# A change to a kernel

A Trainium2 kernel in raw Bass. Each change is traced through the code before it is run; then its result is given, and at the end why.

## The inputs

From the reference program:

~~~python
D_MODEL = 1024
BATCH = 1
SEQ = 256
DEPTH = 1
DEC_BATCH = 8
DEC_SEQ = 8
PAST_LEN = 2048
PAGE_SIZE = 128
W_LRU = D_MODEL
N_LRU_BLOCKS = 8
LRU_BLOCK = W_LRU // N_LRU_BLOCKS
CONV_WIDTH = 4
LRU_C = 8.0
RWKV_HEAD = 64
N_RWKV_HEADS = D_MODEL // RWKV_HEAD
W_RWKV = N_RWKV_HEADS * RWKV_HEAD
LORA_W = 64
LORA_A = 64
LORA_G = 160
RWKV_COLS = 3 * W_RWKV + LORA_W + LORA_A + LORA_G
GN_EPS = 64e-5
IN_COLS = 2 * W_LRU + RWKV_COLS + 2 * D_MODEL
N_GROUPS = 4
EXPERTS_PER_GROUP = 8
N_EXPERTS = N_GROUPS * EXPERTS_PER_GROUP
D_EXPERT = 256
TOP_K_INNER = 2
NORM_EPS = 1e-6
kernel_name = 'hawk_rwkv7_hier_moe_step'
~~~

The reference program's inputs, by name, type and shape:

~~~text
x_prompt: float32 [1, 256, 1024]
x_sample: float32 [8, 8, 1024]
state_conv: float32 [1, 8, 3, 1024]
state_lru: float32 [1, 8, 1024]
state_shift: float32 [1, 8, 3360]
state_wkv: float32 [1, 8, 16, 64, 64]
norm1: float32 [1, 1024]
w_in: float32 [1, 1024, 7456]
conv_w: float32 [1, 4, 1024]
conv_b: float32 [1, 1024]
lru_wx: float32 [1, 8, 128, 128]
lru_bx: float32 [1, 1024]
lru_wa: float32 [1, 8, 128, 128]
lru_ba: float32 [1, 1024]
lru_a_param: float32 [1, 1024]
rwkv_mu: float32 [1, 3360]
rwkv_w0: float32 [1, 1024]
rwkv_w2: float32 [1, 64, 1024]
rwkv_a0: float32 [1, 1024]
rwkv_a2: float32 [1, 64, 1024]
rwkv_g2: float32 [1, 160, 1024]
rwkv_k_k: float32 [1, 1024]
rwkv_k_a: float32 [1, 1024]
rwkv_r_k: float32 [1, 16, 64]
rwkv_ln_w: float32 [1, 1024]
rwkv_ln_b: float32 [1, 1024]
w_out: float32 [1, 1024, 1024]
norm2: float32 [1, 1024]
router_group: float32 [1, 1024, 4]
router_group_b: float32 [1, 4]
router_expert: float32 [1, 1024, 32]
router_expert_b: float32 [1, 32]
exp_gate: float32 [1, 32, 1024, 256]
exp_up: float32 [1, 32, 1024, 256]
exp_down: float32 [1, 32, 256, 1024]
final_norm: float32 [1024]
~~~

## The kernel

This version passes the check below. Parts that the changes do not touch are left out, as marked.

~~~python
from contextlib import ExitStack
import concourse.bass as bass
from concourse import mybir
F32 = mybir.dt.float32
I32 = mybir.dt.int32
U32 = mybir.dt.uint32
ALU = mybir.AluOpType
ACT = mybir.ActivationFunctionType
AX = mybir.AxisListType
P = 128
D = 1024
KC = D // P
# ... lines 13 to 15 left out
N = NPROMPT + NSAMPLE
# ... lines 17 to 22 left out
RWKV = 3 * D + 64 + 64 + 160
# ... lines 24 to 27 left out
NG, NE_G, NE, DE = 4, 8, 32, 256
CAP = 64
NOV = (2 * N) // (CAP + 1)
QROWS = 512
RING = 6
EMPTY = 4096
COL = {"lx": 0, "ly": D, "r": 2 * D, "k": 3 * D, "v": 4 * D, "gl": 2 * D + RWKV, "gr": 3 * D + RWKV}
# ... lines 35 to 40 left out
        self.order, self.before = order, [x[1] for x in before]
# ... lines 42 to 52 left out
LAST = Products(OWN[:2] + [(f"rows{g}", "a") for g in range(6)] + OWN[2:3] + [("rows6", "a"), ("rows7", "a")] + OWN[3:], AHEAD.order)
# ... lines 54 to 60 left out
for _n, _w in (("ident", 128), ("misc", 4), ("blk", 128), ("blkmean", 128), ("maskp", 128), ("masks", 128), ("lev", 6 * 64),
               ("m0", N), ("m1", N), ("tri", 128), ("ones", 128), ("bm", 8), ("i64", 64), ("e64", 32), ("g4", 4), ("g8", 8),
               ("j9", NOV), ("j64", CAP), ("k64", NE + NOV + 1), ("half01", 1)):
# ... lines 64 to 67 left out
def make_consts():
# ... lines 69 to 74 left out
    put("ident", (r == q) * 1.0)
# ... lines 76 to 96 left out
    put("e64", np.tile(np.arange(NE) * CAP + 1, (P, 1)))
    put("g4", np.tile(NG - np.arange(NG), (P, 1)))
    put("g8", np.tile(NE_G - np.arange(NE_G), (P, 1)))
    put("j9", np.tile(np.arange(NOV), (P, 1)))
    put("misc", np.tile([[-0.5 * E_M05, GN_EPS, EPS, 1.0]], (P, 1)))
    put("j64", np.tile(np.arange(CAP) + 1, (P, 1)))
    put("k64", np.tile(np.arange(NE + NOV + 1) * CAP + 0.5, (P, 1)))
    put("half01", (r >= CAP) * 1.0)
    tok = np.arange(P)[:, None] + P * np.arange(3)[None]
    ids = (np.concatenate([tok, tok + QROWS], 1) - EMPTY).astype(np.float32)
    return c, ids
class Chain:
    def __init__(self, eng, sem, i=0, per=0, before=0):
        self.eng, self.sem, self.base, self.n = eng, sem, (i * per + before if per else 0), 0
    def go(self, ins):
        ins.then_inc(self.sem, 1)
        self.n += 1
    def wait(self):
        self.eng.wait_ge(self.sem, self.base + self.n)
    def step(self, ins):
        self.go(ins)
        self.wait()
# ... lines 119 to 121 left out
def hawk_rwkv7_moe(nc, a, o):
    ctx = ExitStack()
    with ctx:
        def sb(name, shape, dt=F32):
            return ctx.enter_context(nc.sbuf_tensor(name, shape, dt))
        sems = {}
        def S(name):
            if name not in sems:
                sems[name] = ctx.enter_context(nc.semaphore("s_" + name))
            return sems[name]
        bank = [ctx.enter_context(nc.psum_tensor(f"bank{j}", [P, 512], F32)) for j in range(8)]
# ... lines 133 to 135 left out
        ident, blk = C("ident"), C("blk")
# ... lines 137 to 142 left out
        n2 = sb("n2", [P, KC])
# ... lines 144 to 160 left out
        scratch2 = sb("scratch2", [P, 3 * D])
        xt = scratch2[:, :].rearrange("p (t d) -> p t d", t=3)
        scratch = sb("scratch", [P, 4096])
        xn = scratch[:, 0:3 * D].rearrange("p (t d) -> p t d", t=3)
        strows = scratch[0:32, 3 * D:4 * D]
# ... lines 166 to 216 left out
        def stacked(n, rows=slice(0, P), swap=0):
            c = bk_at + P * n + CH * swap
            return vecs[rows, c:c + P]
# ... lines 220 to 255 left out
        mflat = merged[:].rearrange("p k n -> p (k n)")
        wo = [wall[:, j * D:j * D + D] for j in range(7)] + [vecs[:, 8192:8192 + D]]
        x1 = wkv[:, 0:3 * D].rearrange("p (t d) -> p t d", t=3)
        xn2 = wkv[:, 3 * D:6 * D].rearrange("p (t d) -> p t d", t=3)
        x1h, xn2h = x1[:, 2, 0:512], xn2[:, 2, 0:512]
        ONE_HOT, ON_CHIP = 2, 2
        disp = wkv[:, 2560:2560 + 3 * ONE_HOT * CAP].rearrange("p (t e s) -> p t e s", t=3, e=ONE_HOT)
        fnh = scratch3[:, D:D + 512]
# ... lines 264 to 266 left out
        wdn = [scratch2[:, 0:2048], wall[:, 4096:6144], wkv[:, 3 * D:3 * D + 2048], xflat[:, 0:2048], None]
        dn_parts = {4: [wkv[:, 5 * D:6 * D], mflat[:, 2048:2560], xflat[:, 2048:2560]],
                    5: [wall[:, 6144:7168], wkv[:, 2560:3072], wkv[:, 6144:6656]]}
        def down(b, j, d):
            if b == RING:
                return once_dn[2 * j + d]
            if b < 4:
                return wdn[b][:, D * j + 512 * d:D * j + 512 * d + 512]
# ... lines 275 to 278 left out
            if b == RING:
                return once_gu[:, :, k, :] if k < KC - 1 else once_k7
            return shared[k // 4][:, 0:2048].rearrange("p (g k f) -> p g k f", g=2, k=4)[:, :, k % 4, :]
        once = sb("once", [P, 2 * (KC - 1) * DE])
        once_gu = once[:].rearrange("p (g k f) -> p g k f", g=2, k=KC - 1)
        spent = consts[:, CONST["blk"][0]:CONST["m1"][1]]
        once_k7 = spent[:, 0:512].rearrange("p (g f) -> p g f", g=2)
        once_dn = [spent[:, 512:1024], spent[:, 1024:1536], rtb[:], lasts[:, 0:512]]
        def buf(e):
            return e if e <= RING else (e - RING - 1) % RING
        def use(e):
            return 1 if e <= RING else (e - RING - 1) // RING + 2
        def held_by(e):
            return e - RING if use(e) > 2 else e - RING - 1
# ... lines 293 to 299 stand in the diff
        th, hh, hT = (vecs[:, 9216 + 128 * j:9344 + 128 * j] for j in range(3))
        ya = [wall[:, 0:3 * D].rearrange("p (t d) -> p t d", t=3), scratch[:, 0:3 * D].rearrange("p (t d) -> p t d", t=3)]
        late = consts[:, CONST["blk"][0]:CONST["m1"][1]]
        slotT = [late[:, 256 * t:256 * t + 256].rearrange("p (e c) -> p e c", e=ON_CHIP) for t in range(2)]
        slotT.append(late[:, 512:640].rearrange("p (e c) -> p e c", e=ON_CHIP))
        dup = late[:, 640:1408].rearrange("p (t e c) -> p t e c", t=3, e=ON_CHIP)
        fnb = consts[:, CONST["blk"][0] + 640:CONST["blk"][0] + 640 + D]
        gate2 = [vrows, vT]
        fb = [bank[j] for j in (0, 1, 2, 5, 4)]
        sl2, ge, ge2 = (sb(n, [P, 3 * ON_CHIP]).rearrange("p (t e) -> p t e", t=3) for n in ("sl2", "ge", "ge2"))
        rw = sb("rw", [P, KC, NG + NE])
        rb = sb("rb", [P, NG + NE])
        lg = sb("lg", [P, 3, NG + NE])
        r1 = sb("r1", [P, 3, 24])
        dg, cg, ohg = sb("dg", [P, 3, NG]), sb("cg", [P, 3, NG]), sb("ohg", [P, 3, NG])
        le, leg, cand = sb("le", [P, 3, NE_G, NG]), sb("leg", [P, 3, NE_G]), sb("cand", [P, 3, NE_G])
        oh = [sb("oh1", [P, 3, NE_G]), sb("oh2", [P, 3, NE_G])]
        OH = [wkv[:, 6656 + 96 * q:6752 + 96 * q].rearrange("p (t g e) -> p t g e", t=3, g=NG) for q in range(2)]
        Mk, slot = sb("Mk", [P, 3, NE]), sb("slot", [P, 3, NE])
        cnt, xe, incl, exb = (sb(n, [P, NE]) for n in ("cnt", "xe", "incl", "exb"))
        le9 = vecs[0:1, 8192:8192 + NOV * NE].rearrange("p (j e) -> p j e", j=NOV)
        ovf = sb("ovf", [1, 16])
        ovi = sb("ovi", [1, 16], I32)
        ids = sb("ids_sb", [P, 6])
        sl6, dv6 = sb("sl6", [P, 6]), sb("dv6", [P, 6])
# ... lines 325 to 332 stand in the diff
        yhalf = ybuf.rearrange("r (h f) -> (r h) f", h=2)
        assert at[0] <= 6848 and taken_to[0] <= 2080 and taken_to[1] <= 2144, (at, taken_to)
        block = ctx.enter_context(nc.Block())
        def vcol(name, i, j=0):
            return vT[:, bass.ds(i + (VEC[name] + j), 1)]
        def tpbank(L, name):
            return bank[L.bank(name)][:, 0:N]
        def tp_ready(eng, L, i, name):
            eng.wait_ge(S("tp"), L.made(i, name))
        def taken(eng, L, i, name):
            e, n = L.taken(i, L.names.index(name))
            eng.wait_ge(S("taken_" + e), n)
        def seq(ap, at, pad, a0, a1):
            return ap[:, at:at + NB * (pad + TB)].rearrange("p (b t) -> p b t", b=NB)[:, :, a0:a1]
# ... lines 347 to 359 left out
        def _(sp):
# ... lines 361 to 363 left out
            sp.dma_start(wbuf["lx"][:], w_in[:, :, 5 * D:5 * D + 128]).then_inc(S("w_lx"), 16)
            sp.dma_start(wbuf["ly"][:], w_in[:, :, 5 * D + 128:5 * D + 256]).then_inc(S("w_ly"), 16)
# ... lines 366 to 368 left out
            sp.dma_start(wbuf["gl"][:, :, 0:32], w_in[:, :, 5 * D + 256:5 * D + 288]).then_inc(S("w_gl"), 16)
# ... lines 370 to 373 left out
            def next_loads(i, p):
                if i is not None:
                    free(i, "za")
                for dst, src in small:
                    sp.dma_start(dst, src[:, bass.ds(p * P, P)]).then_inc(S("w2a2_in"), 16)
                if i is not None:
                    free(i, "lx")
                for n in ("r", "k", "v", "lx"):
                    src = w_in[:, :, bass.ds(p * P + COL[n], P)]
                    if i is None and n == "lx":
# ... lines 384 to 390 left out
            def own_loads(i, first):
                for n in ["ly", "gl", "gr"]:
                    src = w_in[:, :, bass.ds(i * P + COL[n], P)]
# ... lines 394 to 396 left out
                    if n == "ly":
                        if not first:
                            sp.wait_ge(S("s0t"), i)
                        for h in range(2):
                            for x in range(2):
                                src = heads[h, x, :, :, bass.ds(i, 1), :].rearrange("v b q k -> v b (q k)")
                                sp.dma_start(s0raw[at64(x), :, HEAD * h:HEAD * h + HEAD], src).then_inc(S("s0_in"), 16)
                for j, name in enumerate(("lru_wx", "lru_wa")):
                    src = a[name][0].rearrange("n d e -> d n e")[:, bass.ds(i, 1), :].rearrange("d n e -> d (n e)")
                    sp.dma_start(wxa[:, j, :], src).then_inc(S("wxa_in"), 16)
                for dst, src in lora:
                    src = src[:, bass.ds(i * P, P)]
# ... lines 409 to 417 left out
            def gu_src(name, e):
                return a[name][0].rearrange("e (p k) f -> p e (k f)", k=KC)[:, bass.ds(e, 1), :].rearrange("p e x -> p (e x)")
            def dn_src(e):
                return a["exp_down"][0].rearrange("e (j p) d -> p e j d", p=P)[:, bass.ds(e, 1)].rearrange("p e j d -> p (e j) d")
            def load_gu(b, e):
                for g, name in enumerate(("exp_gate", "exp_up")):
                    if b < 5:
                        sp.dma_start(wgu[b][:, g].rearrange("p k f -> p (k f)"), gu_src(name, e)).then_inc(S(f"ewg{b}"), 16)
                    else:
                        for x in range(2):
                            sp.dma_start(shared[x][:, D * g:D * g + D], gu_src(name, e)[:, D * x:D * x + D]).then_inc(S("ewg5"), 16)
# ... lines 429 to 445 left out
            def load_dn(b, e, parts=(0, 1, 2)):
                if b < 4:
                    sp.dma_start(wdn[b].rearrange("p (j d) -> p j d", j=2), dn_src(e)).then_inc(S(f"ewd{b}"), 16)
                else:
                    for x in parts:
                        t, (j, c0, c1) = dn_parts[b][x], ((0, 0, D), (1, 0, 512), (1, 512, D))[x]
# ... lines 452 to 471 left out
            sp.wait_ge(S("xn2d"), 64)
# ... lines 473 to 479 left out
            def next_gu(e):
                sp.wait_ge(S("gu"), held_by(e) + 1)
                load_gu(buf(e), e)
            def next_dn(e):
                sp.wait_ge(S("dn"), held_by(e) + 1)
                load_dn(buf(e), e)
# ... lines 486 to 495 left out
            n_ov = sp.value_load(ovi[0:1, NOV:NOV + 1], min_val=0, max_val=NOV)
            with sp.If(n_ov > 0):
                with sp.Fori(0, NOV) as j:
                    e = sp.value_load(ovi[0:1, bass.ds(j, 1)], min_val=0, max_val=NE - 1)
# ... lines 500 to 502 left out
                sp.wait_ge(S("y_out0"), 8 * (NE - ON_CHIP) + 16 * NOV)
            sp.wait_ge(S("gu"), max(LAST_OF[2], LAST_OF[4]) + 1)
            for j in range(2):
                sp.wait_ge(S(f"y_out{j}"), 8 * (NE - ON_CHIP))
            for q in range(2):
                for t in range(2):
                    sp.dma_start(ya[q][:, t, :], ybuf[QROWS * q + t * P:QROWS * q + t * P + P, :]).then_inc(S(f"ya{q}{t}"), 16)
                for h in range(2):
                    src = ybuf[QROWS * q + NPROMPT:QROWS * q + N, 512 * h:512 * h + 512]
# ... lines 512 to 520 left out
        def _(pool):
            for name, key in VECTORS[7:]:
                pool.dma_start(vec_rows(name), vec_src(name, key)).then_inc(S("pool_dma"), 16)
            pool.dma_start(ids[:], a["ids"]).then_inc(S("rt_in"), 16)
            pool.dma_start(rw[:, :, 0:NG], a["router_group"][0].rearrange("(k p) g -> p k g", p=P)).then_inc(S("rt_in"), 16)
            pool.dma_start(rw[:, :, NG:], a["router_expert"][0].rearrange("(k p) g -> p k g", p=P)).then_inc(S("rt_in"), 16)
            pool.dma_start(n2[:], a["norm2"].rearrange("o (p k) -> p (o k)", k=KC)).then_inc(S("rt_in"), 16)
            pool.dma_start(rb[:, 0:NG], a["router_group_b"].broadcast_to([P, NG])).then_inc(S("rt_in"), 16)
            pool.dma_start(rb[:, NG:], a["router_expert_b"].broadcast_to([P, NE])).then_inc(S("rt_in"), 16)
            pool.wait_ge(S("first_in"), 16)
            pool.wait_ge(S("merged"), 1)
            for q in range(2):
                for j in range(N // 64):
                    pool.dma_start(ybuf[QROWS * q + 64 * j:QROWS * q + 64 * j + 64, :].rearrange("r (n c) -> r n c", c=64),
                                   ident[0:64, None, 64:128].broadcast_to([64, D // 64, 64])).then_inc(S("pool_dma"), 16)
# ... lines 536 to 557 stand in the diff
            def carry(cell):
                nc.gpsimd.tensor_tensor(ovf[0:1, cell:cell + 1], misc[0:1, 0:1], misc[0:1, 0:1], ALU.add).then_inc(S("o_idx"), 1)
            n_ov = pool.value_load(ovi[0:1, NOV:NOV + 1], min_val=0, max_val=NOV)
            with pool.If(n_ov > 0):
                with pool.Fori(0, NOV) as j:
# ... lines 563 to 573 stand in the diff
                pool.wait_ge(S("y_out0"), 8 * (NE - ON_CHIP) + 16 * NOV)
        @block.tensor
        def _(pe):
            mm, tr = nc.tensor.matmul, nc.tensor.transpose
            pe.wait_ge(S("first_in"), 16)
            pe.wait_ge(S("vec_in"), 16 * 7)
            pe.wait_ge(S("pool_dma"), 16 * 6)
            tr(bank[0][:, 0:128], vrows[:], ident).then_inc(S("vecT"), 1)
            for j in range(6):
                t, (_, n) = j // 2, TILES[j // 2]
                b = bank[3 + j % 4]
                pe.wait_ge(S("xn"), t + 1)
                if j >= 4:
                    pe.wait_ge(S("xnT"), j - 3)
# ... lines 588 to 591 left out
            def states():
                pe.wait_ge(S("st_in"), 16 * 7)
                for c in range(KC):
                    tr(bank[2][:, 32 * c:32 * c + 32], strows[:, c * P:c * P + P], ident[0:32, 0:32])
                for c in range(NMU):
                    w = min(P, RWKV - c * P)
                    tr(bank[1][0:w, 8 * c:8 * c + 8], shrows[:, c * P:c * P + w], ident[0:8, 0:8])
                tr(bank[2][:, 256:256 + NMU + KC], murows[0:NMU + KC, :], ident[0:NMU + KC, 0:NMU + KC]).then_inc(S("vecT"), 1)
# ... lines 600 to 608 left out
            def unread(b, n):
                for _ in range(n):
                    mm(b, ident, ident[:, None, :].broadcast_to([P, b.shape[1] // P, P]), start=True, stop=True)
            def room(L, i, name):
                j = L.names.index(name) - 2
                if j < 0 and L is not AHEAD:
# ... lines 615 to 641 left out
            def turn(i, first, last):
# ... lines 643 to 647 left out
                def own(u, e):
                    b = bank[2 + u % 2] if u < 4 else bank[7 if e else 4]
                    rows, cols = place(u, e)
                    c, n = 256 * (u // 2) + 128 * e if u < 4 else 0, cols.start // CH
                    return mm(b[:, c:c + 128], stacked(n, rows, e if u == 4 else 0), ar[rows, 0:2, cols], start=True, stop=True)
# ... lines 653 to 660 left out
                for j in range(2):
# ... lines 662 to 665 left out
                    for e in range(2):
                        tr(b[:, 128 * e:128 * e + 128], stacked(2 * j + e), ident)
                    tr(b[:, 384:512], vm[:, 128 - c0:256 - c0], ident)
                    tr(b[:, 256:384], ar[:, 0, c0:c0 + 128], ident).then_inc(S("tm_ps"), 1)
                def samples():
                    pe.wait_ge(S("am"), i * 3 + 3)
                    for h in range(2):
                        unit = ident[:, at64(h)]
# ... lines 674 to 679 left out
                    for b in range(4):
                        q = tr(bank[4][:, 128 * b:128 * b + 128], s0raw[:, b, :], ident)
                    q.then_inc(S("s0t"), 1)
                def ahead(n, half, needs):
# ... lines 684 to 687 left out
                    else:
                        rows(2 * "rkv".index(n) + half)
# ... lines 690 to 692 left out
                def rows(g):
                    room(L, i, f"rows{g}")
                    for c in range(*ROWS[g]):
                        w, at = min(P, RWKV - c * P), P * (c - ROWS[g][0])
                        q = tr(bank[L.bank(f"rows{g}")][0:9, at:at + w], lastP[0:w, c, :], ident[0:w, 0:w])
# ... lines 698 to 740 left out
                if last:
                    rows(6)
                    rows(7)
# ... lines 744 to 790 left out
                def from_state(c):
# ... lines 792 to 797 left out
                    mm(bank[5][:, 128 * c:128 * c + 128], ident, St, start=True, stop=False, skip_group_check=True)
# ... lines 799 to 816 left out
                for c in range(1, NCH):
# ... lines 818 to 821 left out
                    if c == 1:
# ... lines 823 to 825 left out
                        for h in range(2):
                            q = mm(bank[7][at64(h), 256:N], ysm[:, 1].rearrange("p b t -> p (b t)"), ident[:, at64(h)],
# ... lines 828 to 852 left out
                tr(bank[4][:, 0:128], Sst[:, NCH - 1, :], ident)
                pe.wait_ge(S("supd"), i + 1)
                for b in range(4):
                    q = tr(bank[7][:, 128 * b:128 * b + 128], s1T[:, 2 * b:2 * b + 2, :].rearrange("p b v -> p (b v)"), ident)
# ... lines 857 to 892 left out
            def x2(t):
                n = TILES[t][1]
                pe.wait_ge(S("x1r"), t + 1)
                if t == 2:
                    pe.wait_ge(S("xn2T"), 3)
                    for c in range(4):
                        q = tr(bank[7][:, c * P:c * P + P], x1h[:, c * P:c * P + P], ident)
                    q.then_inc(S("x2T_ps"), 1)
                    return
                for j in range(2):
                    if t:
                        pe.wait_ge(S("xn2T"), 2 * t + j - 1)
                    for c in range(4):
                        d = (4 * j + c) * P
                        q = tr(bank[0 if j else 7][:, c * P:c * P + n], x1[0:n, t, d:d + P], ident[0:n, 0:n])
# ... lines 908 to 916 left out
            for c in range(KC):
                q = tr(bank[1 if c < 4 else 5][0:36, 128 * (c % 4):128 * (c % 4) + 128], lastL[:, c, :], ident)
# ... lines 919 to 955 left out
            for k in range(KC):
                c = P * (k % 4)
                q = tr(bank[1 if k < 4 else 4][:, c:c + P], xg01[:, k:D:KC], ident)
                if k % 4 == 3:
                    q.then_inc(S("gT_ps"), 1)
            def places():
                pe.wait_ge(S("hot"), 1)
                for c in range(6):
                    n = TILES[c % 3][1]
                    for x in range(2):
                        q = mm(bank[1][at64(x), 0:NE + NOV], cell[0:n, c, :], which[0:n, c, :], start=(c == 0), stop=(c == 5),
                               skip_group_check=True)
                q.then_inc(S("idx_ps"), 1)
            def T(b, src, top):
                r = at64(1 if top else 0)
# ... lines 971 to 978 stand in the diff
                return q
            def DN(b, w):
                for j in range(2):
# ... lines 982 to 989 stand in the diff
                else:
# ... lines 991 to 1003 stand in the diff
            def dn(e):
                pe.wait_ge(S("hT"), e + 1)
                landed(e, "d")
                if e >= 2:
                    pe.wait_ge(S("ye"), e - 1)
                DN(bank[6 + e % 2], buf(e)).then_inc(S("dn"), 1)
            def slot_rows(part):
                if part == 0:
                    pe.wait_ge(S("dup"), 1)
                    for t in range(2):
                        for x in range(ON_CHIP):
                            q = tr(bank[5][:, 256 * t + 128 * x:256 * t + 128 * x + 128], dup[:, t, x, :], ident)
                else:
                    pe.wait_ge(S("late"), 1)
                    for x in range(ON_CHIP):
                        q = tr(bank[5][:, 64 * x:64 * x + 64], dup[0:64, 2, x, :], ident[0:64, 0:64])
                q.then_inc(S("late_ps"), 1)
            def final_gains(part):
                if part:
                    pe.wait_ge(S("late"), 3)
                for c in range(4):
                    r = NMU + KC + 4 * part + c
                    q = mm(bank[5][:, P * c:P * c + P], ident[0:NROWS, r:r + 1].broadcast_to([NROWS, P]), murows[:], start=True, stop=True)
                q.then_inc(S("late_ps"), 1)
            def hot_out(x):
                pe.wait_ge(S("ye"), NE - ON_CHIP + 1 + x)
                for t in range(3):
                    for d in range(2):
                        b = fb[2 * t + d][:] if t < 2 else fb[4][at64(d), :]
                        q = mm(b, slotT[t][at64(d), x, :], ye[at64(d), x, :], start=(x == 0), stop=(x == 1 and t < 2), skip_group_check=True)
                    if x == 1 and t < 2:
                        q.then_inc(S("fin_ps"), 1)
            up(0)
            places()
            up(1)
            turn_h(0)
            dn(0)
# ... lines 1041 to 1051 stand in the diff
                if e in (10, 12):
                    slot_rows(e // 2 - 5)
                if e == 14:
                    pe.wait_ge(S("late"), 2)
                    final_gains(0)
                if e == 16:
                    final_gains(1)
            dn(NE - 1)
            pe.wait_ge(S("late"), 4)
            hot_out(0)
            hot_out(1)
            pe.wait_ge(S("ov"), 1)
            n_ov = pe.value_load(ovi[0:1, NOV:NOV + 1], min_val=0, max_val=NOV)
            with pe.If(n_ov > 0):
                with pe.Fori(0, NOV) as j:
# ... lines 1067 to 1073 stand in the diff
                    mm(bank[6][:, 0:128], ident, ident, start=True, stop=True)
                    GU(bank[3], xgT[:, 0], 0).then_inc(S("gu"), 1)
                    pe.wait_ge(S("h"), j + (NE + 1))
                    tr(bank[3][:, 256:384], hh, ident).then_inc(S("hT_ps"), 1)
                    pe.wait_ge(S("hT"), j + (NE + 1))
                    mm(bank[6][:, 0:128], ident, ident, start=True, stop=True)
                    DN(bank[6], 0).then_inc(S("dn"), 1)
            for q in range(2):
                pe.wait_ge(S(f"ya{q}2"), 32)
                last = mm(fb[4][:], gate2[q][:], ya[q][:, 2, 0:512], start=False, stop=(q == 1), skip_group_check=True)
            last.then_inc(S("fin_ps"), 1)
            both_halves(9)
        @block.scalar
        def _(act):
# ... lines 1088 to 1098 left out
            for t, (_, n) in enumerate(TILES):
# ... lines 1100 to 1102 left out
                A(rowst[0:n, 3 + t:4 + t], rowst[0:n, t:t + 1], ACT.Sqrt, bias=misc[0:n, 2:3], scale=1.0 / D).then_inc(S("rms"), 1)
# ... lines 1104 to 1118 left out
            def evac_pad(L, i, name, buf, pad):
                tp_ready(act, L, i, name)
                A(buf[:, pad:pad + 256], tpbank(L, name)[:, 0:256], ACT.Copy)
                A(seq(buf, pad + 256, pad, pad, pad + TB), s88(tpbank(L, name)[:, 256:N]), ACT.Copy).then_inc(S("taken_a"), 1)
# ... lines 1123 to 1132 left out
            def rate_in(L, i, p):
                tp_ready(act, L, i, "zw")
                if L is AHEAD:
                    act.wait_ge(S("dve_pre"), 9)
                A(tw[:], tpbank(L, "zw"), ACT.Tanh, bias=half[:, bass.ds(p, 1)], scale=0.5).then_inc(S("taken_a"), 1)
            def rate(L, i, p):
                tp_ready(act, L, i, "za")
                A(ta[:], tpbank(L, "za"), ACT.Tanh, bias=half[:, bass.ds(p + 8, 1)], scale=0.5).then_inc(S("taken_a"), 1)
            def key(p):
                act.wait_ge(S("mixed"), p * 3 + 5)
                A(kk2[:], km[:], ACT.Square, scale=vT[:, bass.ds(p + VEC["k_k"], 1)]).then_inc(S("kk2"), 1)
            def rows(L, i, g):
                c0, w = P * ROWS[g][0], min(P * ROWS[g][1], RWKV) - P * ROWS[g][0]
                tp_ready(act, L, i, f"rows{g}")
                dst = rowP[0][:, c0:c0 + w] if g < 5 else rowP[1][:, c0 - NROW0:c0 - NROW0 + w]
                A(dst, bank[L.bank(f"rows{g}")][0:9, 0:w], ACT.Copy).then_inc(S("taken_a"), 1)
# ... lines 1149 to 1151 left out
            def turn(i, first, last):
# ... lines 1153 to 1182 left out
                if last:
                    for g in range(6):
                        rows(L, i, g)
# ... lines 1186 to 1193 left out
                if last:
                    rows(L, i, 6)
                    rows(L, i, 7)
# ... lines 1197 to 1201 left out
                A(tgx[:], tpbank(L, "gx"), ACT.Tanh, bias=half[:, bass.ds(i + 16, 1)], scale=0.5).then_inc(S("taken_a"), 1)
                tp_ready(act, L, i, "ga")
                A(tga[:], tpbank(L, "ga"), ACT.Tanh, bias=half[:, bass.ds(i + 24, 1)], scale=0.5).then_inc(S("taken_a"), 1)
                taken(act, L, i, "ga")
                A(la[:], tga[:], ACT.Exp, bias=ls4[:, bass.ds(i, 1)], scale=ls4[:, bass.ds(i, 1)])
                A(lth[:], tga[:], ACT.Tanh, bias=ls4[:, bass.ds(i, 1)], scale=ls4[:, bass.ds(i, 1)]).then_inc(S("la"), 1)
# ... lines 1208 to 1248 left out
                act.dma_start(o["wkv_p"][0, 0].rearrange("(q h) v k -> q (h v) k", h=2)[bass.ds(i, 1)]
                              .rearrange("q p k -> (q p) k"), so_p[:]).then_inc(S("wkv_out"), 16)
                for h in range(2):
                    for x in range(2):
                        act.dma_start(o["wkv_s"][0].rearrange("(b x) (q h) v k -> h x v b q k", h=2, x=2)[h, x, :, :, bass.ds(i, 1), :]
# ... lines 1254 to 1274 left out
            def root(t, k):
                n = TILES[t][1]
                if t == 2:
                    act.wait_ge(S("sum2"), k)
                    A(rowst[:, 5:6], bank[1][:, 0:1], ACT.Sqrt, bias=misc[:, 2:3], scale=1.0 / D).then_inc(S("rms"), 1)
                    return
                act.wait_ge(S("sumsq"), 3 * k + t + 1)
                A(rowst[0:n, 3 + t:4 + t], rowst[0:n, t:t + 1], ACT.Sqrt, bias=misc[0:n, 2:3], scale=1.0 / D).then_inc(S("rms"), 1)
# ... lines 1283 to 1311 left out
            for t in range(2):
                act.wait_ge(S("xn2"), t + 1)
                act.dma_start(xn2d[t * P:t * P + P, :], xn2[:, t, :]).then_inc(S("xn2d"), 16)
            act.wait_ge(S("xn2"), 3)
            for h in range(2):
                act.dma_start(xn2d[NPROMPT:N, 512 * h:512 * h + 512], xn2h[at64(h), :]).then_inc(S("xn2d"), 16)
# ... lines 1318 to 1324 left out
            for e in range(NE):
                act.wait_ge(S("gu"), e + 1)
# ... lines 1327 to 1342 left out
            n_ov = act.value_load(ovi[0:1, NOV:NOV + 1], min_val=0, max_val=NOV)
            with act.If(n_ov > 0):
                with act.Fori(0, NOV) as j:
                    act.wait_ge(S("gu"), j + (NE + 1))
# ... lines 1347 to 1356 left out
        def _(dve):
            TT, TS, STT, CP = nc.vector.tensor_tensor, nc.vector.tensor_scalar, nc.vector.scalar_tensor_tensor, nc.vector.tensor_copy
# ... lines 1359 to 1371 left out
            def by_row(t):
# ... lines 1373 to 1375 left out
                TS(rstd[0:n, t, 0:n], ident[0:n, 0:n], rowst[0:n, 6 + t:7 + t], None, MUL).then_inc(S("xn"), 1)
# ... lines 1377 to 1385 left out
            CP(vT[:], bank[0][:, 0:128]).then_inc(S("vecc"), 1)
# ... lines 1387 to 1392 left out
            for j, n in enumerate(("w0", "a0", "lru_bx", "lru_ba")):
                ch.go(TS(half[:, 8 * j:8 * j + 8], vT[:, VEC[n]:VEC[n] + 8], 0.5, None, MUL))
            dve.wait_ge(S("lsa"), 3)
            ch.step(STT(lst[:, 0, :], vT[:, VEC["a_param"]:VEC["a_param"] + 8], 0.0, lst[:, 2, :], MIN, SUB))
            ch.go(TS(ls4[:], lst[:, 0, :], 4.0, None, MUL))
            dve.wait_ge(S("vecT"), 2)
            ch.go(CP(shT[:, 0:26, :], bank[1][:, 0:208].rearrange("p (c b) -> p c b", b=8)))
            ch.go(CP(shT[0:32, 26, :], bank[1][0:32, 208:216]))
            ch.go(CP(cvT[:], bank[2][:, 0:256].rearrange("p (c b) -> p c b", b=32)))
            ch.step(CP(muT[:], bank[2][:, 256:256 + NMU + KC]))
            def mix(ch, buf, w, chunk, out, fin=None, backwards=False):
                cc = chunk if not isinstance(chunk, int) else chunk
                ch.go(CP(seq(buf, 257, 1, 0, 1)[0:w].rearrange("p b t -> p t b"), shT[0:w, bass.ds(cc, 1), :]))
                ch.go(CP(lastP[0:w, bass.ds(cc, 1), 0:1], buf[0:w, None, 256:257]))
                ch.step(CP(lastP[0:w, bass.ds(cc, 1), 1:9], seq(buf, 257, 1, 8, 9)[0:w].rearrange("p b t -> p t b")))
                ch.step(TT(dif[0:w, :], buf[0:w, 0:328], buf[0:w, 1:329], SUB))
                m = muT[0:w, bass.ds(cc, 1)]
                if backwards:
                    ch.go(STT(vm_last, chunks(dif[:, 0:256]), m, chunks(buf[:, 1:257]), MUL, ADD))
                else:
                    ch.go(STT(out[:, 0:256], dif[0:w, 0:256], m, buf[0:w, 1:257], MUL, ADD))
                q = STT(s88(out[:, 256:N]), dif[0:w, 256:328].rearrange("p (b t) -> p b t", b=NB)[:, :, 1:9], m,
                        seq(buf, 257, 1, 1, 9)[0:w], MUL, ADD)
# ... lines 1416 to 1422 left out
            for j in range(3):
                q = CP(rowst[:, 9 + j:10 + j], misc[:, 3:4])
                q.then_inc(S("mixed" if j else "pre_mix"), 1)
            CP(rowst[:, 8:9], misc[:, 3:4]).then_inc(S("mixed"), 1)
            dve.wait_ge(S("lwt"), 1)
            ch.go(TS(lw[:, 1, :], lw[:, 1, :], 0.5, 0.5, MUL, ADD))
            TS(lw[0:32, 2, :], lw[0:32, 2, :], 0.5, 0.5, MUL, ADD).then_inc(S("lw"), 1)
# ... lines 1430 to 1433 left out
            def key(ch, p):
                ch.go(TS(kk[:], km[:], vcol("k_k", p), None, MUL))
            def decays(ch, L, i):
                taken(dve, L, i, "zw")
                ch.step(TS(tw[:], tw[:], 1.0, None, ADD))
                nc.vector.tensor_tensor_scan(wsh[:], C("m0"), tw[:], 0.0, MUL, ADD).then_inc(S("cum"), 1)
            def rates(ch, L, i, p):
                taken(dve, L, i, "za")
                ch.step(TS(ta[:], ta[:], 0.5, 0.5, MUL, ADD))
                ch.step(TS(kp[:], ta[:], 1.0, vcol("k_a", p), SUB, MUL))
# ... lines 1444 to 1449 left out
            def norm2(L, i):
                tp_ready(dve, L, i, "ss")
                TS(nrm[:], tpbank(L, "ss"), 1e-24, None, MAX).then_inc(S("taken_d"), 1)
# ... lines 1453 to 1461 left out
            def totals(ch):
                ch.go(CP(ends[:, 0:4], dec[:, CH - 1:256:CH]))
                ch.go(CP(ends[:, 4:12], dec[:, 256 + TB - 1:N:TB]))
                TT(ar[:, 1, :], rm[:], dec[:], MUL).then_inc(S("ops"), 1)
            def lru_end(L, i, p):
# ... lines 1467 to 1469 left out
                ch.go(CP(lastL[:, bass.ds(p, 1), 27:36], hbuf[:, None, 255:N:TB]))
# ... lines 1471 to 1474 left out
            def gn_end(ch, L, i, p, part):
# ... lines 1476 to 1480 left out
                elif part == 1:
                    ch.wait()
                    step(TT(yc[:], yc[:], gns[:], MUL))
                    ch.go(TS(yc[:], yc[:], vcol("ln_w", p), vcol("ln_b", p), MUL, ADD))
                else:
# ... lines 1486 to 1488 left out
                    TT(merged[:, bass.ds(p, 1), :], yc[:, None, :], lruo[:, None, :], ADD).then_inc(S("merged"), 1)
                    assert ch.n == DVE_TAIL, ch.n
            def turn(i, first, last):
# ... lines 1492 to 1523 left out
                step(TS(ysq[:], ysq[:], 0.044715, 1.0, MUL, ADD))
# ... lines 1525 to 1544 left out
                go(CP(seq(pad3, 259, 3, 0, 3), cvT[:, bass.ds(i, 1), 0:24].rearrange("p o (b j) -> p (o b) j", j=3)))
                go(CP(lastL[:, bass.ds(i, 1), 0:3], pad3[:, None, 256:259]))
                step(CP(lastL[:, bass.ds(i, 1), 3:27].rearrange("p o (b j) -> p (o b) j", j=3), seq(pad3, 259, 3, 8, 11)))
                step(TS(cacc[:, 0:344], pad3[:, 0:344], vcol("conv_w", i), vcol("conv_b", i), MUL, ADD))
# ... lines 1549 to 1577 left out
                CP(W5[:], bank[2][:, 0:4 * BLK].rearrange("p (u c) -> p u c", c=BLK)).then_inc(S("lvW"), 1)
# ... lines 1579 to 1583 left out
                for e in range(2):
                    r = diag(e, 0)
                    q = CP(Yd[r, 0:4, e, cols5(1)], bank[3][r, 0:4 * BLK].rearrange("p (u c) -> p u c", c=BLK))
# ... lines 1587 to 1594 left out
                step(TS(lm[:], lth[:], -1.0, 1.0, MUL, ADD))
# ... lines 1596 to 1598 left out
                TS(lm[:], lm[:], 1e-34, None, MAX).then_inc(S("m2"), 1)
# ... lines 1600 to 1614 left out
                go(CP(yT[:, 0:256], bank[3][:, 0:256]))
# ... lines 1616 to 1634 left out
                step(TT(fix[:], la[:, 256:N:TB], cvT[:, bass.ds(i, 1), 24:32].rearrange("p o b -> p (o b)"), MUL))
# ... lines 1636 to 1662 left out
            EQ, GE, GT, LE = ALU.is_equal, ALU.is_ge, ALU.is_gt, ALU.is_le
# ... lines 1664 to 1669 left out
            def plain(t):
                dst, x = (xn2h, x1h) if t == 2 else (xn2[:, t, :], x1[:, t, :])
                TS(dst, x, rowst[:, 6 + t:7 + t], None, MUL).then_inc(S("xn2"), 1)
            def scale(t, gains, sem):
                x = x1h if t == 2 else x1[:, t, :]
                STT(x, x, rowst[:, 6 + t:7 + t], gains, MUL, MUL).then_inc(S(sem), 1)
# ... lines 1676 to 1721 left out
            step(STT(first, bank[6][:, 0:96].rearrange("p (t e) -> p t e", t=3)[:, :, 0:ONE_HOT], 1.0, Mk[:, :, 0:ONE_HOT], ADD, MUL))
            TT(disp, first[:, :, :, None].broadcast_to([P, 3, ONE_HOT, CAP]),
               C("j64")[:, None, None, :].broadcast_to([P, 3, ONE_HOT, CAP]), EQ).then_inc(S("disp"), 1)
            go(CP(slot[:], bank[6][:, 0:96].rearrange("p (t e) -> p t e", t=3)))
            go(STT(sl2, bank[6][:, 0:96].rearrange("p (t e) -> p t e", t=3)[:, :, NE - ON_CHIP:], 1.0, Mk[:, :, NE - ON_CHIP:], ADD, MUL))
            step(CP(cnt[:], bank[6][:, 96:128]))
            step(TS(xe[:], cnt[:], CAP + 0.5, None, GT))
            for j in range(2, (N - 1) // CAP + 1):
                step(STT(xe[:], cnt[:], CAP * j + 0.5, xe[:], GT, ADD))
            step(nc.vector.tensor_tensor_scan(incl[:], C("ones")[:, 0:32], xe[:], 0.0, MUL, ADD))
            step(TT(exb[:], incl[:], xe[:], SUB))
            step(TS(exb[:], exb[:], float(CAP), float((NE - 1) * CAP + 1), MUL, ADD))
            step(TT(exb[:], exb[:], C("e64"), SUB))
            OH_S = le[:].rearrange("p t e g -> p t (e g)")
            step(TS(OH_S, slot[:], CAP - 0.5, None, GT))
# ... lines 1737 to 1743 left out
            step(TT(over, sl6[:, :, None].broadcast_to([P, 6, NE + NOV + 1]), C("k64")[:, None, :].broadcast_to([P, 6, NE + NOV + 1]), GE))
            go(TT(which, over[:, :, 0:NE + NOV], over[:, :, 1:NE + NOV + 1], SUB))
            step(RED(dv6[:, :, None], over[:, :, 1:NE + NOV + 1], AX.X, ADD))
            step(STT(dv6[:], dv6[:], -float(CAP), sl6[:], MUL, ADD))
            dve.wait_ge(S("rt_in"), 16 * 6)
            step(TT(which, which, ids[:, :, None].broadcast_to([P, 6, NE + NOV]), MUL))
            TT(cell, dv6[:, :, None].broadcast_to([P, 6, CAP]), C("j64")[:, None, :].broadcast_to([P, 6, CAP]), EQ).then_inc(S("hot"), 1)
            for j in range(2):
                dve.wait_ge(S("gT_ps"), j + 1)
                for b in range(2):
                    q = TT(xgT[:, b, 4 * j:4 * j + 4, :], bank[4 if j else 1][:].rearrange("p (k b s) -> p k b s", k=4, b=2)[:, :, b, :],
                           n2[:, 4 * j:4 * j + 4, None].broadcast_to([P, 4, CAP]), MUL)
                q.then_inc(S("gT"), 1)
            step(TT(le9, incl[0:1, None, :].broadcast_to([1, NOV, NE]), C("j9")[0:1, :, None].broadcast_to([1, NOV, NE]), LE))
            step(RED(ovf[:, 0:NOV], le9, AX.X, ADD))
            go(TS(ovf[:, 0:NOV], ovf[:, 0:NOV], NE - 1.0, None, MIN))
            step(CP(ovf[:, NOV:NOV + 1], incl[0:1, 31:32]))
# ... lines 1761 to 1769 stand in the diff
                dve.wait_ge(S("gexp"), 2)
                step(RED(col(3), dg[:], AX.X, ADD))
                step(TS(col(4), col(7), 1.0, None, ADD))
                step(TT(col(4), col(4), col(3), MUL))
                step(nc.vector.reciprocal(col(8), col(4)))
                step(TT(col(9), col(8), col(7), MUL))
            def slots():
                mine = [OH[q].rearrange("p t g e -> p t (g e)")[:, :, NE - ON_CHIP:] for q in range(2)]
                go(TT(ge, mine[0], r1[:, :, 8:9].broadcast_to([P, 3, ON_CHIP]), MUL))
                step(TT(ge2, mine[1], r1[:, :, 9:10].broadcast_to([P, 3, ON_CHIP]), MUL))
                go(TT(ge, ge, ge2, ADD))
                for q in range(2):
                    go(TS(gate2[q][:], ident, r1[:, 2, 8 + q:9 + q], None, MUL))
                for t in range(3):
                    go(TT(dup[:, t].rearrange("p e (d s) -> p e d s", d=2), sl2[:, t, :, None, None].broadcast_to([P, ON_CHIP, 2, CAP]),
                          C("j64")[:, None, None, :].broadcast_to([P, ON_CHIP, 2, CAP]), EQ))
                ch.wait()
                for t in range(3):
                    q = TT(dup[:, t], dup[:, t], ge[:, t, :, None].broadcast_to([P, ON_CHIP, 2 * CAP]), MUL)
                    if t < 2:
                        go(q)
                q.then_inc(S("dup"), 1)
            def slot_columns(part):
                dve.wait_ge(S("late_ps"), part + 1)
                if part == 0:
                    CP(late[:, 0:512], bank[5][:]).then_inc(S("late"), 1)
                else:
                    CP(late[:, 512:640], bank[5][:, 0:128]).then_inc(S("late"), 1)
            def outputs(e):
                dve.wait_ge(S("dn"), e + 1)
# ... lines 1800 to 1809 stand in the diff
                if e:
                    dve.wait_ge(S("hT_ps"), e)
# ... lines 1812 to 1819 stand in the diff
                    slots()
                if e in (11, 13):
                    slot_columns((e - 11) // 2)
            outputs(NE - 1)
            dve.wait_ge(S("ov"), 1)
            n_ov = dve.value_load(ovi[0:1, NOV:NOV + 1], min_val=0, max_val=NOV)
            with dve.If(n_ov > 0):
                with dve.Fori(0, NOV) as j:
                    dve.wait_ge(S("gT_ps"), j + (NE + 1))
                    TT(xgT[:, 0], bank[7][:].rearrange("p (k s) -> p k s", k=KC), n2[:, :, None].broadcast_to([P, KC, CAP]), MUL).then_inc(S("gT"), 1)
                    dve.wait_ge(S("th"), j + (NE + 1))
                    STT(th, th, 1.0, bank[3][:, 0:128], ADD, MUL).then_inc(S("thg"), 1)
                    dve.wait_ge(S("thg"), j + (NE + 1))
                    STT(hh, th, 0.5, bank[3][:, 128:256], MUL, MUL).then_inc(S("h"), 1)
                    dve.wait_ge(S("dn"), j + (NE + 1))
                    dve.wait_ge(S("y_out0"), j * 16 + 8 * (NE - ON_CHIP))
                    CP(ye[:, 0, :], bank[6][:]).then_inc(S("ye"), 1)
# ... lines 1837 to 1881 left out
~~~

## The check

Each version is built for the chip and then run in the instruction-level simulator with its race detector on. The run must end, and the outputs must be finite and agree with the reference within bounds. A version can fail by a data race, a semaphore race, a deadlock, NaN or inf, wrong values, a read of memory that it has not written, or a refusal by the build. The simulator fills memory that was never written with NaN and refuses most reads of bytes that still belong to an earlier tile.

## Change 1, to the kernel above

~~~diff
--- before.py
+++ after.py
@@ -293,7 +293,7 @@
         LAST_OF = {buf(e): e for e in range(NE)}
         def signals(b, what):
             return (64 if b == 5 else 32) if what == "g" else (48 if b >= 4 else 16)
-        xg = [mflat[CAP * (j // 2):CAP * (j // 2) + CAP, D * (j % 2):D * (j % 2) + D] for j in range(4)]
+        xg = [mflat[:, D * j:D * j + D] for j in range(2)]
         xg01 = mflat[:, 0:D]
         xgT = scratch2[:, 2048:3072].rearrange("p (b k s) -> p b k s", b=2, k=KC)
         ye = vecs[:, 8192:9216].rearrange("p (b d) -> p b d", b=2)
@@ -325,8 +325,8 @@
         over = mflat[:, 1024:1024 + 6 * (NE + NOV + 1)].rearrange("p (q e) -> p q e", q=6)
         which = mflat[:, 1280:1280 + 6 * (NE + NOV)].rearrange("p (q e) -> p q e", q=6)
         cell = mflat[:, 1536:1536 + 6 * CAP].rearrange("p (q s) -> p q s", q=6)
-        rowf, tokf = sb("rowf", [P, NE + NOV]), sb("tokf", [CAP, NE + NOV])
-        gidx, sidx = sb("gidx", [CAP, NE + NOV], U32), sb("sidx", [P, NE + NOV], U32)
+        rowf, tokf = sb("rowf", [P, NE + NOV]), sb("tokf", [P, NE + NOV])
+        gidx, sidx = sb("gidx", [P, NE // 2 + NOV], U32), sb("sidx", [P, NE + NOV], U32)
         gidxo, sidxo = sb("gidxo", [CAP, 1], U32), sb("sidxo", [P, 1], U32)
         xn2d = nc.dram_tensor("xn2d", (N, D), F32, kind="Internal").ap()
         ybuf = nc.dram_tensor("ybuf", (2 * QROWS, D), F32, kind="Internal").ap()
@@ -536,22 +536,26 @@
             pool.wait_ge(S("pool_dma"), 16 * 6 + 32 * (N // 64))
             pool.wait_ge(S("idx"), 1)
             pool.wait_ge(S("xn2d"), 64)
-            def gather(j, e, sem):
-                pool.indirect_dma_start(xg[j], None, xn2d, bass.IndirectOffsetOnAxis(ap=e, axis=0), bounds_check=N - 1,
+            def gather(rows, e, sem):
+                pool.indirect_dma_start(rows, None, xn2d, bass.IndirectOffsetOnAxis(ap=e, axis=0), bounds_check=N - 1,
                                         oob_is_err=False).then_inc(S(sem), 16)
             def scatter(b, e):
                 pool.indirect_dma_start(yhalf, bass.IndirectOffsetOnAxis(ap=e, axis=0), ye[:, b, :], None,
                                         bounds_check=4 * QROWS - 1, oob_is_err=False).then_inc(S(f"y_out{b}"), 16)
-            for e in range(NE - ON_CHIP + 6):
-                if ONE_HOT <= e < NE:
-                    if e >= ONE_HOT + 4:
-                        pool.wait_ge(S("gT_ps"), e - 3)
-                    gather(e % 4, gidx[:, e:e + 1], f"xg{e % 4}")
-                if e >= 6:
-                    if e == 6:
-                        pool.wait_ge(S("idx"), 2)
-                    pool.wait_ge(S("ye"), e - 5)
-                    scatter(e % 2, sidx[:, e - 6:e - 5])
+            def scatters(e):
+                if e == 0:
+                    pool.wait_ge(S("idx"), 2)
+                for x in range(2):
+                    pool.wait_ge(S("ye"), e + x + 1)
+                    scatter(x, sidx[:, e + x:e + x + 1])
+            for p in range(1, NE // 2):
+                if p >= 3:
+                    pool.wait_ge(S("gT_ps"), 2 * (p - 1))
+                gather(xg[p % 2], gidx[:, p:p + 1], f"xg{p % 2}")
+                if p >= 4:
+                    scatters(2 * (p - 4))
+            for e in range(NE - 8, NE - ON_CHIP, 2):
+                scatters(e)
             pool.wait_ge(S("ov"), 1)
             for j in range(2):
                 pool.wait_ge(S(f"y_out{j}"), 8 * (NE - ON_CHIP))
@@ -563,11 +567,11 @@
                     pool.wait_ge(S("gT_ps"), j + NE)
                     pool.wait_ge(S("y_out0"), j * 16 + 8 * (NE - ON_CHIP))
                     carry(12)
-                    nc.gpsimd.tensor_copy(gidxo[:], gidx[:, bass.ds(j + NE, 1)]).then_inc(S("o_idx"), 1)
+                    nc.gpsimd.tensor_copy(gidxo[:], gidx[0:CAP, bass.ds(j + NE // 2, 1)]).then_inc(S("o_idx"), 1)
                     nc.gpsimd.tensor_copy(sidxo[:], sidx[:, bass.ds(j + NE, 1)]).then_inc(S("o_idx"), 1)
                     pool.wait_ge(S("o_idx"), j * 5 + 3)
                     carry(13)
-                    gather(0, gidxo[:, 0:1], "xg0")
+                    gather(xg[0][0:CAP, :], gidxo[:, 0:1], "xg0")
                     pool.wait_ge(S("ye"), j + (NE + 1))
                     carry(14)
                     scatter(0, sidxo[:, 0:1])
@@ -971,8 +975,10 @@
                 for k in range(KC):
                     q = tr(b[:, CAP * k:CAP * k + CAP], src[:, k:D:KC], ident[r, r])
                 return q
-            def GU(b, xT, w):
+            def GU(b, xT, w, e=None):
                 for k in range(KC):
+                    if e is not None and k % 4 == 0:
+                        pe.wait_ge(S("gT"), e // 2 * 2 + 1 + k // 4)
                     for f in range(2):
                         q = mm(b[64 * f:64 * f + 64, 0:256], xT[:, k, :], gate_up(w, k)[:, :, 128 * f:128 * f + 128],
                                start=(k == 0), stop=(k == KC - 1))
@@ -982,8 +988,6 @@
                     for d in range(2):
                         q = mm(b[64 * d:64 * d + 64, :], hT[:, 64 * j:64 * j + 64], down(w, j, d), start=(j == 0), stop=(j == 1))
                 return q
-            def rows_in(e):
-                return 16 * (e // 4 + (1 if e % 4 >= ONE_HOT else 0))
             def landed(e, what):
                 if e == RING:
                     pe.wait_ge(S("ew6"), 16 * 8)
@@ -991,13 +995,16 @@
                     pe.wait_ge(S(f"ew{what}{buf(e)}"), signals(buf(e), what) * use(e))
             def up(e):
                 landed(e, "g")
-                pe.wait_ge(S("gT"), max(e + 1, ONE_HOT))
                 if e >= 2:
                     pe.wait_ge(S("h"), e - 1)
-                GU(bank[2 + e % 2], xgT[:, e % 2], buf(e)).then_inc(S("gu"), 1)
-            def turn_rows(e):
-                pe.wait_ge(S(f"xg{e % 4}"), rows_in(e))
-                T(bank[e % 2], xg[e % 4], e % 4 >= 2).then_inc(S("gT_ps"), 1)
+                GU(bank[2 + e % 2], xgT[:, e % 2], buf(e), e).then_inc(S("gu"), 1)
+            def turn_rows(p):
+                pe.wait_ge(S(f"xg{p % 2}"), 16 * ((p + 1) // 2))
+                for k in range(KC):
+                    c = P * (k % 4)
+                    q = tr(bank[k // 4][:, c:c + P], xg[p % 2][:, k:D:KC], ident)
+                    if k % 4 == 3:
+                        q.then_inc(S("gT_ps"), 1)
             def turn_h(e):
                 pe.wait_ge(S("h"), e + 1)
                 tr(bank[4][:, 0:128], hh, ident).then_inc(S("hT_ps"), 1)
@@ -1041,11 +1048,11 @@
             turn_h(1)
             dn(1)
             pe.wait_ge(S("idx"), 1)
-            turn_rows(2)
+            turn_rows(1)
             for e in range(2, NE):
                 up(e)
-                if e + 1 < NE:
-                    turn_rows(e + 1)
+                if e % 2 == 0 and e + 2 < NE:
+                    turn_rows(e // 2 + 1)
                 if e > 2:
                     dn(e - 1)
                 turn_h(e)
@@ -1067,7 +1074,7 @@
                     pe.wait_ge(S("xg0"), j * 16 + 16 * (NE // 4))
                     pe.wait_ge(S("ye"), j + NE)
                     mm(bank[6][:, 0:128], ident, ident, start=True, stop=True)
-                    T(bank[7], xg[0], False).then_inc(S("gT_ps"), 1)
+                    T(bank[7], xg[0][0:CAP, :], False).then_inc(S("gT_ps"), 1)
                     pe.wait_ge(S("ewg0"), j * 32 + 32 * (use(LAST_OF[0]) + 1))
                     pe.wait_ge(S("ewd0"), j * 16 + 16 * (use(LAST_OF[0]) + 1))
                     pe.wait_ge(S("gT"), j + (NE + 1))
@@ -1761,9 +1768,11 @@
             CP(ovi[:, 0:NOV + 1], ovf[:, 0:NOV + 1]).then_inc(S("ov"), 1)
             dve.wait_ge(S("idx_ps"), 1)
             step(TS(rowf[:], bank[1][:, 0:NE + NOV], float(EMPTY), None, ADD))
-            step(TS(tokf[:], rowf[0:CAP, :], QROWS - 0.5, -float(QROWS), GE, MUL))
-            step(TT(tokf[:], tokf[:], rowf[0:CAP, :], ADD))
-            CP(gidx[:], tokf[:]).then_inc(S("idx"), 1)
+            step(TS(tokf[:], rowf[:], QROWS - 0.5, -float(QROWS), GE, MUL))
+            step(TT(tokf[:], tokf[:], rowf[:], ADD))
+            CP(gidx[0:CAP, 0:NE // 2], tokf[0:CAP, 0:NE:2])
+            CP(gidx[0:CAP, NE // 2:], tokf[0:CAP, NE:])
+            CP(gidx[CAP:P, 0:NE // 2], tokf[CAP:P, 1:NE:2]).then_inc(S("idx"), 1)
             def gates():
                 step(TS(rowf[:], rowf[:], 2.0, C("half01"), MUL, ADD))
                 CP(sidx[:], rowf[:]).then_inc(S("idx"), 1)
@@ -1800,10 +1809,14 @@
                 if e >= 2:
                     dve.wait_ge(S(f"y_out{e % 2}"), 16 * (e // 2))
                 CP(ye[:, e % 2, :], bank[6 + e % 2][:]).then_inc(S("ye"), 1)
-            def gained(bank_cols, e):
-                dve.wait_ge(S("gT_ps"), e + 1)
-                TT(xgT[:, e % 2], bank_cols.rearrange("p (k s) -> p k s", k=KC), n2[:, :, None].broadcast_to([P, KC, CAP]), MUL).then_inc(S("gT"), 1)
+            def gained(p, j, b):
+                dve.wait_ge(S("gT_ps"), 2 * p + j + 1)
+                TT(xgT[:, 0:2, 4 * j:4 * j + 4, :].rearrange("p b k s -> p k b s"), b[:].rearrange("p (k b s) -> p k b s", k=4, b=2),
+                   n2[:, 4 * j:4 * j + 4, None, None].broadcast_to([P, 4, 2, CAP]), MUL).then_inc(S("gT"), 1)
             for e in range(NE):
+                if e % 2 and e < NE - 1:
+                    dve.wait_ge(S("gu"), e + 1)
+                    gained(e // 2 + 1, 0, bank[0])
                 dve.wait_ge(S("th"), e + 1)
                 STT(th, th, 1.0, bank[2 + e % 2][:, 0:128], ADD, MUL).then_inc(S("thg"), 1)
                 dve.wait_ge(S("thg"), e + 1)
@@ -1812,8 +1825,8 @@
                 STT(hh, th, 0.5, bank[2 + e % 2][:, 128:256], MUL, MUL).then_inc(S("h"), 1)
                 if e == 1:
                     gates()
-                if 1 <= e < NE - 1:
-                    gained(bank[(e + 1) % 2][:], e + 1)
+                if e % 2 and e < NE - 1:
+                    gained(e // 2 + 1, 1, bank[1])
                 if e:
                     outputs(e - 1)
                 if e == RING + 2:
~~~

### Trace

**Step 1. The diff, hunk by hunk.**
- `xg`: four 64-row slots become two 128-row slots, `mflat[:, 0:1024]` and `mflat[:, 1024:2048]`.
- `tokf` grows to 128 partitions. `gidx` becomes [128, 16+9].
- Pool: `gather` takes its destination rows. The loop runs pairs p = 1..15 on semaphores `xg0` and `xg1`, with scatters two at a time and a tail for 24, 26, 28.
- Pool overflow: `gidx[0:CAP, j + 16]`, and a gather into `xg[0][0:CAP, :]`.
- PE: `GU` takes the `gT` waits per half of k. `rows_in` goes. `up` loses its `gT` wait. `turn_rows(p)` fills banks 0 and 1, with two `gT_ps` increments.
- PE main order: `turn_rows(1)` after `dn(1)`, then one pair at each even e.
- PE overflow: `T` reads 64 rows of `xg[0]`.
- DVE: `tokf` is computed on 128 rows, and three copies fill `gidx`.
- DVE: `gained(p, j, b)` handles a half of k for both experts. Half 0 moves to the head of each odd trip, and half 1 stays after `h`.

**Step 2. Sizes and overlaps.** N = 256 + 64 = 320, so `mflat` has 2560 columns and NOV = 640 // 65 = 9. `over` covers 1024..1276, `which` 1280..1526 and `cell` 1536..1920, all inside the new `xg[1]`. Can gather 1 overwrite them while PE reads them? Pool first passes `pool.wait_ge(S("idx"), 1)`. DVE raises it after `dve.wait_ge(S("idx_ps"), 1)`, which sits on the last matmul of `places()`. Matmuls complete in program order, so those reads are over. Gather 2 overwrites `xg01`; its transposes precede `places()` on PE, so the same chain covers it. The piece `mflat[:, 2048:2560]` in `dn_parts` lies beyond both slots.

**Step 3. Index columns.** Pair p needs expert 2p on rows 0..63 and 2p+1 on rows 64..127. `tokf[0:CAP, 0:NE:2]` and `tokf[CAP:P, 1:NE:2]` give exactly that at column p. `places()` writes both halves of bank 1 through `at64(x)`, so `rowf` has values on all 128 rows. Overflow columns 16..24 are written only on rows 0..63, and `gidx[0:CAP, ...]` reads only those. The operands of each copy start on the same partition, 0 or 64.

**Step 4. Gather counts.** Odd p = 1..15 gives 8 gathers, so `xg1` ends at 128. Even p = 2..14 gives 7, so `xg0` ends at 112. The wait `16 * ((p + 1) // 2)` gives 16 at p=1, 16 at p=2, 32 at p=3, 112 at p=14 and 128 at p=15, each matching its gather. The first overflow trip brings `xg0` to 128, equal to `16 * (NE // 4)`. Slot reuse at p needs `turn_rows(p-2)`, whose second increment makes `gT_ps` 2 + 2(p-2) = 2(p-1), the waited value.

**Step 5. `gT` and `gT_ps` totals.** The first pair gives 2 of each and fifteen pairs give 30, so both end at 32. The overflow waits `j + NE` and `j + (NE + 1)` agree. `GU(2)` waits for 3 before k=0 and 4 before k=4; `GU(31)` waits for 31 and 32.

**Step 6. Reuse of `xgT` and banks 0 and 1.** DVE overwrites `xgT` for both experts after `dve.wait_ge(S("gu"), e + 1)` with e odd, when the second expert's matmuls are complete. PE rewrites banks 0 and 1 in `turn_rows(e//2 + 1)` only after `up(e)` has waited for `gT` e+2, meaning both reads of the previous pair ended. A DVE read of bank 0 beside PE writes to bank 1 uses different banks, which the Trainium skill's PSUM page allows.

**Step 7. First trips, PE against DVE.** Half 0 now stands before the gate work in the trip. Is its producer issued early enough at e=1?

PE's order is `up(0)`, `places()`, `up(1)`, `turn_h(0)`, `dn(0)`, `turn_h(1)`, `dn(1)`, `pe.wait_ge(S("idx"), 1)`, `turn_rows(1)`.

DVE e=0: th, thg, `h` = 1. PE passes `turn_h(0)` and raises `hT_ps` to 1. DVE must still write `hT` for `dn(0)`; the printed context places its wait, `dve.wait_ge(S("hT_ps"), e)`, under `if e:`, so in trip 1 or later for `hT_ps` = 1, inside `if e:`.

DVE e=1: `if e % 2 and e < NE - 1` is true. `dve.wait_ge(S("gu"), 2)` passes after `up(1)`. Then `gained(1, 0, bank[0])` executes `dve.wait_ge(S("gT_ps"), 2 * p + j + 1)`, that is 2*1 + 0 + 1 = 3.

At that time `gT_ps` is 2, from the two `k % 4 == 3` increments of the first pair. The third comes from `turn_rows(1)`, behind `turn_h(1)`, which executes `pe.wait_ge(S("h"), e + 1)` = 2. The increment to 2 is the `STT(hh, ...)` of DVE trip 1, behind the blocked `gained`.

**Step 8. Does anything open the cycle?** One way out would be another `gT_ps` increment. The old code waited `gT_ps` ≥ 3 for expert 2 and expected exactly 2 before it; the initial DVE waits `j + 1` for j = 0, 1 agree. The overflow increment lies after the main loop. Another way out would be an extra `h`: the main loop raises it once per trip, and the overflow trip waits for `j + (NE + 1)`, so exactly 32 come from the loop. Only one has occurred. The engines follow their own in-order streams, and PE's reordering pulls weight loads ahead, not transposes past a blocked wait. In the version before, `gained` for expert 2 stood after `h` in trip 1, so `turn_h(1)`, `dn(1)` and `turn_rows(2)` could proceed. The cycle therefore comes from the moved half alone:
- DVE waits for `gT_ps` = 3 before producing `h` = 2.
- PE waits for `h` = 2, or earlier for the `hT` that DVE's blocked trip also owes, before producing `gT_ps` = 3.

**Step 9. Steady state.** At e=3 DVE needs `gT_ps` 5, from `turn_rows(2)`, which PE issues right after `up(2)` and ahead of `turn_h(3)`. At e=29 it needs 31 from `turn_rows(15)`, issued at PE trip 28. Those trips are sound; only the first pair has its turn placed after `turn_h(1)`.

**Step 10. Scatters.** p = 4..15 issues 0..23 and the tail 24..29, thirty in all, so `y_out0` and `y_out1` reach 240 = 8 * 30. Output 4 needs scatter 2, behind gather 5, which waits for `gT_ps` 8 from `turn_rows(3)` at PE trip 4, ahead of `dn(4)`. No second cycle appears.

**Step 11. Operand legality.** The new `gained` has partition plus three free dimensions (4, 2, 64), one PSUM input and an SBUF input from partition 0. The 128-wide transposes fit four to a bank. Nothing here suggests a refusal.

**Step 12. Weighing.** Sizes, indices, totals and reuse all close. The cycle between DVE trip 1 and PE's `turn_h(1)` depends on no timing or data and comes before any pair gathered from DRAM is used. The forecast is a hang with DVE waiting on `gT_ps` ≥ 3 and PE waiting short of `turn_rows(1)`.

Verdict before the run: it deadlocks (chance of passing: 3 in 100).

### Result

The version deadlocked.

~~~text
DeadlockException: Deadlock detected!
simulate(): machine quiescent with 10 timeline(s) still parked — deadlock:
  Core 0: PE waits for DVE, DVE waits for PE.
  The program has branches, so an instruction said to be still to come may never run.
  Core 0: PE is stuck at I-2419 (Matmult, kernel.py:1010): s_h (Sem222) is 1 and must be >= 2. DVE I-5519 (TensorScalarPtr, kernel.py:1825) would add 1, but comes 3 instructions after I-5514, where DVE is stuck; 31 more instructions would add to it.
  Core 0: DVE is stuck at I-5514 (TensorTensor, kernel.py:1814): s_gT_ps (Sem164) is 2 and must be >= 3. PE I-2431 (Matmult, kernel.py:1005) would add 1, but comes 10 instructions after I-2419, where PE is stuck; 30 more instructions would add to it.
  Core 0: PL is stuck at I-518 (RegisterMove, just before kernel.py:540): s_gT_ps (Sem164) is 2 and must be >= 4. PE I-2431 (Matmult, kernel.py:1005) would add 1, but comes 10 instructions after I-2419, where PE is stuck; 30 more instructions would add to it.
  Core 0: ACT is stuck at I-4089 (Activation, kernel.py:1340): s_hT_ps (Sem223) is 1 and must be >= 2. PE I-2419 (Matmult, kernel.py:1010) would add 1, but PE is stuck at it; 31 more instructions would add to it.
  Co
~~~

## Trying a fix

Step 7 found this cycle: the message has PE at `turn_h(1)` with s_h 1 of 2, and DVE at trip 1's `gained(1, 0, bank[0])` with s_gT_ps 2 of 3. PE must issue `turn_rows(1)` before `turn_h(1)`; that keeps half 0 at the head.

~~~diff
--- before.py
+++ after.py
@@ -1046,8 +1046,8 @@
             turn_h(0)
             dn(0)
+            pe.wait_ge(S("idx"), 1)
+            turn_rows(1)
             turn_h(1)
             dn(1)
-            pe.wait_ge(S("idx"), 1)
-            turn_rows(1)
             for e in range(2, NE):
                 up(e)
~~~

The first pair's turn now precedes `turn_h(1)`, as later pairs' turns do. Its needs come earlier: DVE raises `idx` before its expert loop, and Pool had already issued gather 1 when the run stopped. Counts and the `idx` guard on bank 1 stay unchanged. The risk is a fault in scatters, overflow or `xgT` reuse that the deadlock hid; the recounted waits show none, so a pass is likely. Chance of passing: 85 in 100.

The patched version passed the check.

The run confirms that the cycle is gone and shows no second fault; it does not test the patched version on a chip. The patch cures the fault and keeps every part of the change. `turn_h(1)` and `dn(1)` now queue behind PE's waits for `idx` and the first gather. That order follows from the change itself: with half 0 ahead of `h` in DVE trip 1, `h` = 2 needs `turn_rows(1)` in any case. Delaying the first pair's half 0 until after `h` in DVE trip 1 is another place to mend.

## Why change 1 failed

The deciding rule is that each engine runs its own in-order stream, so a wait also holds back every later signal of that engine, and two such waits can form a cycle. Before the change, DVE's `h` stood ahead of its wait for the gathered rows, so PE's late first turn was harmless. A chip executing the same waits would hang too; not run.

The trace in hindsight. The forecast before the first run was right, and steps 7 and 8 found the real cycle. Step 7 is false in "DVE must still write `hT` for `dn(0)`": PE is stuck at `turn_h(1)`, so it has passed `dn(0)`, whose wait is `hT` ≥ 1, while DVE is still at the head of trip 1. Step 8 repeats this in "or earlier for the `hT` that DVE's blocked trip also owes". ACT, parked on `s_hT_ps` ≥ 2, is the likely writer; its lines are left out. Recounted and true for the main loop: `gT` and `gT_ps` reach 32, `xg0` 112, `xg1` 128, and each `y_out` 240. The pass of the patched version bears on the remaining closures under the simulator only, and it does not show whether the overflow branch, which runs only when `n_ov > 0`, was entered.

To carry over. When a consumer's wait is moved ahead of another signal in the same engine's loop trip, check for every trip whether the producer reaches its item only after waiting for a signal now placed behind the wait. Check the first trip separately, because the producer may issue the first item at another place in its order than the later ones.
